# A change to a kernel

A Trainium2 kernel in Tile for eight cores. Each change is traced through the code before it is run; then its result is given, and at the end why.

## The inputs

From the reference program:

~~~python
D_MODEL = 1024
BATCH = 1
SEQ = 1024
DEPTH = 1
N_MIXERS = 3
MEM_LEN = 256
EPS = 1e-6
A_HEADS = 4
A_DQK = D_MODEL // 8
A_DV = D_MODEL // A_HEADS
A_CHUNK = 64
A_CONV = 4
A_IN = 2 * A_HEADS * A_DQK + 2 * A_HEADS * A_DV + 2 * A_HEADS
B_HEADS = 4
B_DK = D_MODEL // 8
B_DV = D_MODEL // B_HEADS
B_RANK = 16
B_TAU = 16.0
B_CHUNK = 32
B_IN = 2 * B_HEADS * B_DK + 2 * B_HEADS * B_DV + B_RANK
C_GROUP = 16
C_GROUPS = D_MODEL // C_GROUP
C_STATE = 64
DT_MIN = 1e-3
DT_MAX = 1e-1
X_HEADS = 4
X_DH = D_MODEL // X_HEADS
D_FF = ((8 * D_MODEL + 3 * 256 - 1) // (3 * 256)) * 256
kernel_name = 'hybrid_mlstm_gla_s5_xattn_swiglu'
F32 = jnp.float32
~~~

The reference program's inputs, by name, type and shape, before any split over the cores:

~~~text
x: bfloat16 [1, 1024, 1024]
mem: bfloat16 [1, 256, 1024]
norm_mix: bfloat16 [1, 1024]
norm_x: bfloat16 [1, 1024]
norm_ffn: bfloat16 [1, 1024]
norm_mem: bfloat16 [1024]
norm_final: bfloat16 [1024]
a_w_in: bfloat16 [1, 1024, 3080]
a_conv_w: bfloat16 [1, 4, 1024]
a_gate_b: bfloat16 [1, 8]
a_norm: bfloat16 [1, 1024]
a_w_out: bfloat16 [1, 1024, 1024]
b_w_in: bfloat16 [0, 1024, 3088]
b_gate_w2: bfloat16 [0, 16, 512]
b_gate_b: bfloat16 [0, 512]
b_norm: bfloat16 [0, 1024]
b_w_out: bfloat16 [0, 1024, 1024]
c_w_in: bfloat16 [0, 1024, 1024]
c_lam_re: bfloat16 [0, 64, 64]
c_lam_im: bfloat16 [0, 64, 64]
c_log_dt: bfloat16 [0, 64]
c_b_re: bfloat16 [0, 64, 64, 16]
c_b_im: bfloat16 [0, 64, 64, 16]
c_c_re: bfloat16 [0, 64, 16, 64]
c_c_im: bfloat16 [0, 64, 16, 64]
c_d: bfloat16 [0, 1024]
c_w_gate: bfloat16 [0, 1024, 1024]
c_b_gate: bfloat16 [0, 1024]
c_w_out: bfloat16 [0, 1024, 1024]
x_w_q: bfloat16 [1, 1024, 1024]
x_w_kv: bfloat16 [1, 1024, 2048]
x_w_o: bfloat16 [1, 1024, 1024]
f_w_gate: bfloat16 [1, 1024, 2816]
f_w_up: bfloat16 [1, 1024, 2816]
f_w_down: bfloat16 [1, 2816, 1024]
~~~

## The kernel

This version passes the check below. Parts that the changes do not touch are left out, as marked.

~~~python
import concourse.bass as bass
from concourse import mybir
from concourse.libnrt import PhysicalAddress, get_dma_mask_from_physical, logical_to_physical_core_id
from concourse.masks import make_identity
BF = mybir.dt.bfloat16
F32 = mybir.dt.float32
F16 = mybir.dt.float16
ACT = mybir.ActivationFunctionType
ALU = mybir.AluOpType
ENG = mybir.EngineType
# ... lines 11 to 17 stand in the diff
        "mem": (None, "hbm", None),
# ... lines 19 to 47 stand in the diff
    with ExitStack() as es:
        _body(tc, ins, outs, es)
def _body(tc, ins, outs, es):
    nc = tc.nc
    v, s, g, pe, sp = nc.vector, nc.scalar, nc.gpsimd, nc.tensor, nc.sync
    pid = nc.partition_id()
    head = pid // 2
    half = pid % 2
    x = ins["x"]
    w_in = ins["a_w_in"][0]
    con = es.enter_context(tc.sbuf_pool(name="con", bufs=1))
    ar = es.enter_context(tc.sbuf_pool(name="ar", bufs=1))
    ps = es.enter_context(tc.psum_pool(name="ps", bufs=4))
    es.enter_context(tc.manual_schedule(engines={ENG.PE, ENG.Activation, ENG.DVE, ENG.SP, ENG.Pool}))
    KB = 1024
    def A(kb, shape, dt, name):
        return ar.tile(shape, dt, name=name, offset=int(round(kb * KB)))
    def mm(shape, name, dt=F32):
        return ps.tile(shape, dt, name=name, tag="mm", bufs=4)
    def tr(shape, name, dt=F16):
        return ps.tile(shape, dt, name=name, tag="tr", bufs=2)
    def one(shape, name, tag, dt=F32):
        return ps.tile(shape, dt, name=name, tag=tag, bufs=1)
    def dep(inst, on):
        tc.add_manual_dep(inst.ins, on.ins.name, mybir.DependencyInfo(mybir.DependencyClass.Sync, mybir.DependencyReason.DATA))
    chain = []
    def load(out, in_, after=None, window=3):
        i = sp.dma_start(out=out, in_=in_)
        if window and len(chain) >= window:
            dep(i, chain[-window])
        if after is not None:
            dep(i, after)
        chain.append(i)
        return i
    xt = [A(2 * c, [128, 1024], BF, f"x{c}") for c in range(4)]
    wqk = A(8, [128, 8, 256], BF, "wqk")
    wk = A(12, [128, 8, 256], BF, "wk")
    wq = A(16, [128, 8, 256], BF, "wq")
    wqT = A(20, [128, 2, 1024], BF, "wqT")
    memt = A(24, [128, 1024], BF, "memt")
    memT = A(26, [128, 8, 128], F16, "memT")
    wv = A(28, [128, 8, 256], BF, "wv")
    wo = A(32, [128, 2, 1024], BF, "wo")
    wvo = A(36, [128, 8, 512], BF, "wvo")
    z = A(44, [128, 2, 520], F16, "z")
    kT = A(46.5, [128, 2, 128], F16, "kT")
    vT = A(47, [128, 2, 128], BF, "vT")
    xT = A(48, [128, 8, 516], F16, "xT")
    xhn = A(56.5, [3, 1024], F16, "xhn")
    mub = A(60, [128, 512], F32, "mub")
    mb = A(62, [128, 512], F32, "mb")
    mbm = A(64, [128, 4, 128], F32, "mbm")
    qd = A(66, [128, 512], F32, "qd")
    dd = [A(o, [128, 512 - 128 * i], F32, f"d{i}") for i, o in enumerate((68, 70, 120, 121))]
    qkT = A(72, [128, 2, 512], F16, "qkT")
    sg = A(74, [128, 4, 256], F32, "sg")
    vx = A(78, [128, 4, 258], F16, "vx")
    pts = [A(80.25 + 1 * c, [128, 512 - 128 * c], F16, f"p{c}") for c in range(3)] + [A(83.25, [128, 128], F16, "p3")]
    str_ = A(84, [128, 8, 264], F16, "str")
    kw = A(88.25, [128, 4, 128], F16, "kw")
    hs = A(89.25, [128, 8, 2, 64], F16, "hs")
    qb = A(91.25, [128, 512], F16, "qb")
    yb = [A(92.25 + 0.5 * i, [128, 256], F16, f"y{i}") for i in range(4)]
    st = A(94.25, [128, 264], F16, "st")
    c0 = A(94.8125, [128, 264], F16, "c0")
# ... lines 113 to 128 stand in the diff
    hb1 = A(L + 40, [128, 1024], F16, "hb1")
# ... lines 130 to 147 stand in the diff
    for i in range(2):
        s.dma_start(out=vecA[8 + 4 * i:12 + 4 * i, :], in_=ins["a_conv_w"][0][:, bass.ds(head * 128 + 512 * i, 128)])
    wg8 = con.tile([128, 8, 8], BF, name="wg8")
    for c in range(4):
        load(xt[c][:], x[0, bass.ds(half * 512 + c * 128, 128), :], window=0)
    load(xh[:], x[0, bass.ds(half * 509, 3), :], window=0)
    load(wg8[:], kp(w_in[:, 3072:3080]), window=0)
    load(wqk[:, :, 128:256], kp(w_in[:, bass.ds(512 + head * 128, 128)]), window=0)
    load(wqk[:, :, 0:128], kp(w_in[:, bass.ds(head * 128, 128)]), window=0)
    load(wvo[:, :, 0:256], kp(w_in[:, bass.ds(1024 + head * 256, 256)]))
    load(memt[:], ins["mem"][0])
    load(wk[:], kp(ins["x_w_kv"][0][:, bass.ds(head * 256, 256)]))
    load(wq[:], kp(ins["x_w_q"][0]))
    load(wvo[:, :, 256:512], kp(w_in[:, bass.ds(2048 + head * 256, 256)]))
    load(wv[:], kp(ins["x_w_kv"][0][:, bass.ds(1024 + head * 256, 256)]))
    load(wo[:], kp(ins["x_w_o"][0]))
    idf = con.tile([128, 128], F32, name="idf")
    make_identity(nc, idf[:])
    ident = con.tile([128, 128], BF, name="ident")
    v.tensor_copy(ident[:], idf[:])
    idh = con.tile([128, 128], F16, name="idh")
    v.tensor_copy(idh[:], idf[:])
    ones = con.tile([128, 128], F32, name="ones")
    g.memset(ones[:], 1.0)
    tri = con.tile([128, 128], F32, name="tri")
    g.affine_select(out=tri[:], in_=ones[:], compare_op=ALU.is_ge, fill=0.0, base=0, pattern=[[1, 128]], channel_multiplier=-1)
    bigm = con.tile([128, 128], F32, name="bigm")
    g.memset(bigm[:], -BIG)
    g.affine_select(out=bigm[:], in_=bigm[:], compare_op=ALU.is_ge, fill=BIG, base=0,
                    pattern=[[1, 128]], channel_multiplier=-1)
    sel = con.tile([128, 4, 128], F32, name="sel")
    v.tensor_copy(sel[:], idf[:, 0:4].unsqueeze(2).broadcast_to([128, 4, 128]))
    rT = con.tile([128, 128], F32, name="rT")
    v.memset(rT[:], 0.0)
    Ml = con.tile([128, 128], F32, name="Ml")
    v.memset(Ml[:], 0.0)
    two = con.tile([128, 2], F32, name="two")
    g.memset(two[:, 0:1], 0.0)
    g.memset(two[:, 1:2], 1.0)
    epsc = con.tile([128, 1], F32, name="epsc")
    g.memset(epsc[:], EPS)
    hf = con.tile([128, 1], F32, name="hf")
    v.tensor_copy(hf[:], two[:, bass.ds(half, 1)])
    lfp = con.tile([128, 5], F32, name="lfp")
    g.memset(lfp[:, 0:1], 0.0)
    msg = con.tile([128, 4], F32, name="msg")
    g.memset(msg[:], 0.0)
    g.memset(vx[:, :, 256:258], 1.0)
    g.memset(st[:, 256:264], 0.0)
    gb = con.tile([128, 8], BF, name="gb")
    g.dma_start(out=gb[:], in_=ins["a_gate_b"][0:1, :].broadcast_to([128, 8]))
    vecB = con.tile([26, 128], BF, name="vecB")
    g.dma_start(out=vecB[0:8, :], in_=ins["norm_mem"].rearrange("(k p) -> k p", p=128))
    g.dma_start(out=vecB[8:16, :], in_=ins["norm_x"][0].rearrange("(k p) -> k p", p=128))
    g.dma_start(out=vecB[16:24, :], in_=ins["norm_ffn"][0].rearrange("(k p) -> k p", p=128))
    g.dma_start(out=vecB[24:26, :], in_=ins["a_norm"][0].rearrange("(k p) -> k p", p=128))
    s.preload_act_table_set("natural_log_exp_and_others")
    wz = con.tile([128, 512], BF, name="wz")
    v.memset(wz[:], 0.0)
    def warm_pe(n):
        p = mm([128, 512], "pwz")
        for _ in range(n):
            pe.matmul(p[:], wz[:, 0:128], wz[:], start=True, stop=True)
    def rstd(r, ss, n=1024.0):
        s.activation(r, ss, ACT.Ln, scale=1.0 / n, bias=epsc[0:r.shape[0], :])
        s.activation(r, r, ACT.Exp, scale=-0.5)
    def sumsq(eng, src, out, n=128):
        if eng == "s":
            s.activation(junks[0:n, 0:src.shape[-1]], src, ACT.Square, accum_out=out)
        else:
            v.scalar_tensor_tensor(out=junkv[0:n, 0:src.shape[-1]], in0=src, scalar=1.0, in1=src, op0=ALU.mult, op1=ALU.mult, accum_out=out)
    ssx = con.tile([128, 5], F32, name="ssx")
    rx = con.tile([128, 5], F32, name="rx")
    v.memset(ssx[:], 1.0)
    warm_pe(10)
    pga = tr([128, 16], "pga", BF)
    pe.transpose(pga[:], vecA[:], ident[0:16, 0:16])
    ga = con.tile([128, 16], F32, name="ga")
    v.tensor_copy(ga[:], pga[:])
    gmix = ga[:, 0:8]
    for m in range(8):
        g.tensor_scalar(out=dg[:, m, :], in0=ident[:], scalar1=ga[:, 8 + m:9 + m], scalar2=None, op0=ALU.mult)
# ... lines 230 to 232 left out
    for k in range(8):
        pt = (mm if k % 2 else tr)([128, 512], f"ptr{k}", BF)
        for c in range(4):
            pe.transpose(pt[:, c * 128:(c + 1) * 128], xt[c][:, k * 128:(k + 1) * 128], ident[:])
        if k in (1, 4, 6):
            s.activation(xT[:, k, 4:516], pt[:], ACT.Copy, scale=gmix[:, k:k + 1])
        else:
            v.tensor_scalar(out=xT[:, k, 4:516], in0=pt[:], scalar1=gmix[:, k:k + 1], scalar2=None, op0=ALU.mult)
    sumsq("s", xt[3][:], ssx[:, 3:4])
    sumsq("v", xh[:], ssx[0:3, 4:5], n=3)
    rstd(rx[:], ssx[:])
    pk = mm([128, 512], "pk")
    for k in range(8):
        pe.matmul(pk[:], wqk[:, k, 128:256], xT[:, k, 4:516], start=(k == 0), stop=(k == 7))
    pg = one([128, 4, 8], "pg", "b0")
# ... lines 248 to 250 left out
    prT = tr([4, 128], "prT", F32)
    pe.transpose(prT[:], rx[:, 0:4], idf[:])
    v.tensor_copy(rT[0:4, :], prT[:])
    v.tensor_scalar(out=xhn[:], in0=xh[:], scalar1=rx[0:3, 4:5], scalar2=None, op0=ALU.mult)
    gt = con.tile([128, 4, 8], F32, name="gt")
    v.tensor_tensor(out=gt[:], in0=pg[:], in1=rx[:, 0:4].unsqueeze(2).broadcast_to([128, 4, 8]), op=ALU.mult)
    v.tensor_tensor(out=gt[:], in0=gt[:], in1=gb[:].unsqueeze(1).broadcast_to([128, 4, 8]), op=ALU.add)
# ... lines 258 to 262 left out
    v.scalar_tensor_tensor(out=ng[:], in0=fg, scalar=-1.0, in1=fg, op0=ALU.mult, op1=ALU.min)
    v.tensor_copy(ig[:], gt[:, :, bass.ds(head, 1)])
    ig = ig[:, :, 0]
    s.activation(ng[:], ng[:], ACT.Exp)
    s.activation(ng[:], ng[:], ACT.Ln, bias=1.0)
    pq = mm([128, 512], "pq")
    def qproj(ks):
        for k in ks:
            pe.matmul(pq[:], wqk[:, k, 0:128], xT[:, k, 4:516], start=(k == 0), stop=(k == 7))
    qproj(range(0, 2))
    prb = mm([128, 512], "prb")
    for c in range(4):
        pe.matmul(prb[:, c * 128:(c + 1) * 128], sel[:, c, :], rT[:], start=True, stop=True)
    s.copy(rb[:], prb[:])
    pth = tr([128, 8, 4], "pth", F16)
    for k in range(8):
        pe.transpose(pth[:, k, 0:3], xhn[:, k * 128:(k + 1) * 128], idh[0:3, 0:3])
    v.tensor_tensor(out=xT[:, :, 1:4], in0=pth[:, :, 0:3], in1=gmix.unsqueeze(2).broadcast_to([128, 8, 3]), op=ALU.mult)
    lf = con.tile([128, 4], F32, name="lf")
    v.scalar_tensor_tensor(out=lf[:], in0=fg, scalar=0.0, in1=ng[:], op0=ALU.min, op1=ALU.subtract)
    v.tensor_tensor_scan(out=lfp[:, 1:5], data0=ones[:, 0:4], data1=lf[:], initial=0.0, op0=ALU.mult, op1=ALU.add)
    v.tensor_tensor(out=z[:, 1, 4:516], in0=pk[:], in1=rb[:], op=ALU.mult)
    rxh = con.tile([128, 4], F32, name="rxh")
    v.tensor_scalar(out=rxh[:], in0=rx[:, 0:4], scalar1=0.5, scalar2=None, op0=ALU.mult)
    qproj(range(2, 5))
    ph = one([128, 2, 4], "ph", "b1")
    for i in (1, 0):
        for k in range(8):
            pe.matmul(ph[:, i, 0:3], wqk[:, k, i * 128:(i + 1) * 128], xT[:, k, 1:4], start=(k == 0), stop=(k == 7))
    v.tensor_scalar(out=z[:, :, 1:4], in0=ph[:, :, 0:3], scalar1=hf[:], scalar2=None, op0=ALU.mult)
    pF = tr([128, 8], "pF", F32)
    pe.matmul(pF[:, 0:5], ones[:], lfp[:], start=True, stop=False)
    pe.matmul(pF[:, 0:4], tri[:], lf[:], start=False, stop=True)
    u = con.tile([128, 4], F32, name="u")
    v.tensor_tensor(out=u[:], in0=ig, in1=pF[:, 0:4], op=ALU.subtract)
    Fc = con.tile([128, 5], F32, name="Fc")
    v.tensor_copy(Fc[:], pF[:, 0:5])
    qproj(range(5, 8))
    ssm = con.tile([128, 1], F32, name="ssm")
    rm = con.tile([128, 1], F32, name="rm")
    sumsq("s", memt[:], ssm[:])
    rstd(rm[:], ssm[:])
    def conv_mm(i):
        p = mm([128, 512], f"pc{i}")
        for j in range(4):
            pe.matmul(p[:], dg[:, 4 * i + j, :], z[:, i, 1 + j:513 + j], start=(j == 0), stop=(j == 3))
        s.activation(ee[i][:], p[:], ACT.Tanh, scale=0.5)
        return p
    def conv_act(i, p):
        v.scalar_tensor_tensor(out=qkT[:, i, :], in0=ee[i][:], scalar=1.0, in1=p[:], op0=ALU.add, op1=ALU.mult)
    def vproj(c2):
        p = mm([128, 2, 256], f"pv{c2}")
        for c in (2 * c2, 2 * c2 + 1):
            for k in range(8):
                pe.matmul(p[:, c % 2, :], xT[:, k, 4 + c * 128:132 + c * 128], wvo[:, k, 0:256], start=(k == 0), stop=(k == 7))
        for c in (2 * c2, 2 * c2 + 1):
            s.activation(vx[:, c, 0:256], p[:, c % 2, :], ACT.Copy, scale=rx[:, c:c + 1])
    def oproj(c2, which):
        p = mm([128, 2, 256], f"po{c2}{which[0]}")
        for c in which:
            for k in range(8):
                pe.matmul(p[:, c, :], xT[:, k, 4 + (2 * c2 + c) * 128:132 + (2 * c2 + c) * 128], wvo[:, k, 256:512], start=(k == 0), stop=(k == 7))
        for c in which:
            s.activation(sg[:, 2 * c2 + c, :], p[:, c, :], ACT.Tanh, scale=rxh[:, 2 * c2 + c:2 * c2 + c + 1])
    pc1 = conv_mm(1)
    puT = tr([4, 128], "puT", F32)
    pe.transpose(puT[:], u[:], idf[:])
    v.tensor_tensor_scan(out=Ml[0:4, :], data0=ones[0:4, :], data1=puT[:], initial=-1e30, op0=ALU.mult, op1=ALU.max)
    v.tensor_tensor(out=z[:, 0, 4:516], in0=pq[:], in1=rb[:], op=ALU.mult)
    pgb = tr([128, 26], "pgb", BF)
    pe.transpose(pgb[:], vecB[:], ident[0:26, 0:26])
    conv_act(1, pc1)
    gn = con.tile([128, 26], F32, name="gn")
    v.tensor_copy(gn[:], pgb[:])
    gmem, gffn = gn[:, 0:8], gn[:, 16:24]
    pmb = one([128, 512], "pmb", "b0")
    for c in range(4):
        pe.matmul(pmb[:, c * 128:(c + 1) * 128], sel[:, c, :], Ml[:], start=True, stop=True)
    pmt = tr([128, 4], "pmt", F32)
    pe.transpose(pmt[:], Ml[0:4, :], idf[0:4, 0:4])
    vproj(0)
    v.tensor_copy(mub[:, 0:128], pmb[:, 0:128])
    for c in range(1, 4):
        v.tensor_scalar(out=mub[:, c * 128:(c + 1) * 128], in0=pmb[:, c * 128:(c + 1) * 128], scalar1=mub[:, c * 128 - 1:c * 128], scalar2=None, op0=ALU.max)
    nme = con.tile([128, 1], F32, name="nme")
    v.tensor_scalar(out=nme[:], in0=mub[:, 511:512], scalar1=0.0, scalar2=-1.0, op0=ALU.max, op1=ALU.mult)
    v.tensor_tensor(out=msg[:, 0:1], in0=Fc[:, 4:5], in1=nme[:], op=ALU.subtract)
    rec = con.tile([128, 8, 4], F32, name="rec")
    _broadcast(tc, rec, rec[:], msg[:], "R p f -> S p R f", "repeat")
    ws = con.tile([128, 4], F32, name="ws")
    s.activation(ws[:], u[:], ACT.Exp, bias=nme[:])
    muc = con.tile([128, 4], F32, name="muc")
    v.tensor_copy(muc[:, 0:1], pmt[:, 0:1])
    v.tensor_tensor(out=muc[:, 1:4], in0=pmt[:, 1:4], in1=mub[:].rearrange("p (c t) -> p c t", c=4)[:, 0:3, 127], op=ALU.max)
    ptk = tr([128, 512], "ptk", F16)
    for c in range(4):
        pe.transpose(ptk[:, c * 128:(c + 1) * 128], qkT[:, 1, c * 128:(c + 1) * 128], idh[:])
    for c in range(4):
        v.tensor_scalar(out=kw[:, c, :], in0=ptk[:, c * 128:(c + 1) * 128], scalar1=ws[:, c:c + 1], scalar2=None, op0=ALU.mult)
    vproj(1)
    SC = 0.25 * 128.0 ** -0.5
    pc0 = conv_mm(0)
    memn = memt[:].bitcast(F16)
    v.tensor_scalar(out=memn, in0=memt[:], scalar1=rm[:], scalar2=None, op0=ALU.mult)
    pst = one([128, 512], "pst", "b1")
    for c in range(4):
# ... lines 369 to 375 stand in the diff
        pw = tr([128, 1024], f"pw{e}", BF)
        for k in range(8):
            pe.transpose(pw[:, k * 128:(k + 1) * 128], wq[:, k, e * 128:(e + 1) * 128], ident[:])
        s.copy(wqT[:, e, :], pw[:])
    src = head * 2
    m0 = con.tile([128, 1], F32, name="m0")
    v.tensor_tensor(out=memT[:], in0=pmm[:], in1=gmem.unsqueeze(2).broadcast_to([128, 8, 128]), op=ALU.mult)
    conv_act(0, pc0)
    v.tensor_tensor(out=m0[:], in0=rec[:, bass.ds(src, 1), 0], in1=hf[:], op=ALU.mult)
    v.tensor_scalar(out=mb[:], in0=mub[:], scalar1=m0[:], scalar2=None, op0=ALU.max)
    enm = con.tile([128, 4], F32, name="enm")
    v.scalar_tensor_tensor(out=enm[:], in0=muc[:], scalar=m0[:], in1=Fc[:, 0:4], op0=ALU.max, op1=ALU.add)
    gxs = con.tile([128, 8], F32, name="gxs")
    v.tensor_scalar(out=gxs[:], in0=gn[:, 8:16], scalar1=1.0 / 16, scalar2=None, op0=ALU.mult)
    gan = con.tile([128, 2], F32, name="gan")
    v.tensor_scalar(out=gan[:], in0=gn[:, 24:26], scalar1=0.5, scalar2=None, op0=ALU.mult)
    def decay(c):
        n = 512 - c * 128
        if c < 3:
            s.activation(dd[c][:, 128:n], mb[:, (c + 1) * 128:512], ACT.Exp, scale=-1.0, bias=u[:, c:c + 1])
        s.activation(dd[c][:, 0:128], mbm[:, c, :], ACT.Exp, scale=-1.0, bias=u[:, c:c + 1])
# ... lines 397 to 441 stand in the diff
    for j in range(4):
        for c in range(j + 1):
            pe.matmul(pn[j][:, 0:257], pts[c][:, (j - c) * 128:(j - c + 1) * 128], vx[:, c, 0:257], start=(c == 0), stop=False)
        pe.matmul(pn[j][:, 0:257], qb[:, j * 128:(j + 1) * 128], c0[:, 0:257], start=False, stop=True)
        v.scalar_tensor_tensor(out=sg[:, j, :], in0=sg[:, j, :], scalar=1.0, in1=pn[j][:, 0:256], op0=ALU.add, op1=ALU.mult)
        v.tensor_copy(dn[:, j:j + 1], pn[j][:, 256:257])
        s.activation(junks[:, 0:256], pn[j][:, 0:256], ACT.Square, accum_out=ssh[:, j:j + 1])
    pvm = one([128, 2, 128], "pvm", "b0")
# ... lines 450 to 455 stand in the diff
    v.scalar_tensor_tensor(out=dn[:], in0=dn[:], scalar=256.0 * EPS, in1=dn[:], op0=ALU.mult, op1=ALU.mult)
    v.tensor_tensor(out=ssh[:], in0=ssh[:], in1=dn[:], op=ALU.add)
    v.tensor_copy(vT[:], pvm[:])
    ch = con.tile([128, 4], F32, name="ch")
    s.activation(ch[:], ssh[:], ACT.Ln, scale=1.0 / 256)
    s.activation(ch[:], ch[:], ACT.Exp, scale=-0.5)
    py = [tr([128, 512], f"py{k}", F16) for k in range(2)]
    for j in range(4):
        if j == 1:
            s.activation(yb[j][:], sg[:, j, :], ACT.Copy, scale=ch[:, j:j + 1])
        else:
            v.tensor_scalar(out=yb[j][:], in0=sg[:, j, :], scalar1=ch[:, j:j + 1], scalar2=None, op0=ALU.mult)
        for k in range(2):
            pe.transpose(py[k][:, j * 128:(j + 1) * 128], yb[j][:, k * 128:(k + 1) * 128], idh[:])
# ... lines 470 to 475 stand in the diff
            pe.matmul(pvl[:], vT[:, e, :], wo[:, e, n * 512:(n + 1) * 512], start=(e == 0), stop=(e == 1))
        (s.copy if n else v.tensor_copy)(vl[:, n * 512:(n + 1) * 512], pvl[:])
    _broadcast(tc, va, va[:], vl[:], "R p f -> S p R f", "repeat")
    warm_pe(7)
    for k in range(8):
        load(wout[:, k, :], ins["a_w_out"][0][k * 128:(k + 1) * 128, :])
# ... lines 482 to 495 stand in the diff
    ss1 = con.tile([128, 2], F32, name="ss1")
    def wo_mm(n, ks):
        for k in ks:
            hh = k // 2
            pe.matmul(po[n][:], ha[:, k % 2, 2 * hh:2 * hh + 2, :], wout[:, k, hv[n]], start=(k == 0), stop=(k == 7))
    def to_ptb(dst, src_t, n, idt):
        for k in range(4):
            pe.transpose(dst[n][:, k, :], src_t[:, (4 * n + k) * 128:(4 * n + k + 1) * 128], idt[:])
    wo_mm(0, range(8))
    v.tensor_tensor(out=hb1[:, hv[0]], in0=po[0][:], in1=xres[:, hv[0]], op=ALU.add)
    sumsq("s", hb1[:, hv[0]], ss1[:, 0:1])
    wo_mm(1, range(6))
    to_ptb(ptb, hb1, 0, idh)
    s.copy(hT1[:, 0:4, :], ptb[0][:])
    wo_mm(1, range(6, 8))
    v.tensor_tensor(out=hb1[:, hv[1]], in0=po[1][:], in1=xres[:, hv[1]], op=ALU.add)
    sumsq("s", hb1[:, hv[1]], ss1[:, 1:2])
    r1 = con.tile([128, 1], F32, name="r1")
    mx = con.tile([128, 4], F32, name="mx")
    sm = con.tile([128, 4], F32, name="sm")
# ... lines 516 to 522 stand in the diff
    to_ptb(ptb, hb1, 1, idh)
# ... lines 524 to 533 stand in the diff
        one_ = slice(hh, hh + 1)
        v.tensor_reduce(out=mx[:, one_], in_=psc[hh][:], axis=mybir.AxisListType.X, op=ALU.max)
        v.tensor_scalar(out=mx[:, one_], in0=mx[:, one_], scalar1=r1[:], scalar2=-1.0, op0=ALU.mult, op1=ALU.mult)
        s.activation(pr[:, hh, :], psc[hh][:], ACT.Exp, scale=r1[:], bias=mx[:, one_], accum_out=sm[:, one_])
    def normalise(hh):
        one_ = slice(hh, hh + 1)
        v.reciprocal(sm[:, one_], sm[:, one_])
        v.tensor_scalar(out=pr[:, hh, :], in0=pr[:, hh, :], scalar1=sm[:, one_], scalar2=None, op0=ALU.mult)
    def to_pT(b):
# ... lines 543 to 630 stand in the diff
        v.tensor_tensor(out=h3[:, hv[n]], in0=pd[n][:], in1=h2[:, hv[n]], op=ALU.add)
        sumsq("s", h3[:, hv[n]], ss3[:, n:n + 1])
    g.tensor_tensor(out=hg[:, hv[0]], in0=h3[:, hv[0]], in1=gfin[:, hv[0]], op=ALU.mult)
    v.tensor_tensor(out=hg[:, hv[1]], in0=h3[:, hv[1]], in1=gfin[:, hv[1]], op=ALU.mult)
    v.tensor_tensor(out=r3[:], in0=ss3[:, 0:1], in1=ss3[:, 1:2], op=ALU.add)
# ... lines 636 to 648 stand in the diff
~~~

## The check

Each version is built for the chip and then run in the instruction-level simulator with its race detector on. The run must end, and the outputs must be finite and agree with the reference within bounds. A version can fail by a data race, a semaphore race, a deadlock, NaN or inf, wrong values, a read of memory that it has not written, or a refusal by the build. The simulator fills memory that was never written with NaN and refuses most reads of bytes that still belong to an earlier tile. Tile gives a tile its slot at its first write; tiles of one tag take their slots in the order in which the code first writes them, while other ready work may be reordered; a deadlock over slots is found when the kernel is built.

## Change 1, to the kernel above

~~~diff
--- before.py
+++ after.py
@@ -11,7 +11,9 @@
 GROUPS = [list(range(8))]
 EPS = 1e-6
 BIG = 3.0e38
-NCH = 11
+WIDTHS = (256, 256, 256, 256, 256, 128)
+NCH = len(WIDTHS)
+PAIRS = [[0, 1], [2, 3], [4, 5], [6, 7]]
 def input_shard_spec():
     head = ("core_a", "core_b")
     return {
@@ -19,29 +21,43 @@
         "x_w_q": (None, None, head),
         "x_w_o": (None, head, None),
         "a_norm": (None, head),
+        "f_w_gate": (None, None, "hbm"),
+        "f_w_up": (None, None, "hbm"),
+        "f_w_down": (None, "hbm", None),
     }
 def _broadcast(tc, out_tile, out_ap, in_ap, pattern, mode):
     with tc.collective(replica_groups=GROUPS, shared_outs=[out_tile[:]], sems=1) as cc:
         (recv,) = cc.sems
         inc = cc.remote_dma_broadcast_einops(out_ap, in_ap, remote_sem=recv, **{mode: pattern})
         cc.wait_inc(recv, inc, acquire=[out_tile[:]])
-def _gather_to_rank0(tc, out_tile, in_tile):
+def _phys(arm):
+    rank = arm.logical % 8
+    return rank, [logical_to_physical_core_id(arm.logical - rank + r, arm.node_id_4, trn_type="TRN2") for r in range(8)]
+def _swap_in_pair(tc, out_tile, in_tile):
+    with tc.collective(replica_groups=GROUPS, shared_outs=[out_tile[:]], sems=1, alternate_barrier_sems=True) as cc:
+        (recv,) = cc.sems
+        for arm in tc.SwitchCoreId([ENG.Pool], n=128):
+            rank, phys = _phys(arm)
+            mask = get_dma_mask_from_physical(phys[rank], phys[rank ^ 1])
+            to = PhysicalAddress.from_phys(phys[rank ^ 1], node_id=arm.node_id_4)
+            cc.remote_dma(out_tile[:], in_tile[:], remote_sem=recv, pid=to.pnc, routing_id=to.rid, dma_engine_mask=mask)
+            cc.wait_inc(recv, bin(mask).count("1"), acquire=[out_tile[:]])
+def _gather_to_rank0(tc, same_die, other_die, in_tile):
     halves = (slice(0, 512), slice(512, 1024))
-    with tc.collective(replica_groups=GROUPS, shared_outs=[out_tile[:]], sems=3) as cc:
+    landing = [same_die, *other_die]
+    with tc.collective(replica_groups=GROUPS, shared_outs=[t[:] for t in landing], sems=3) as cc:
         for arm in tc.SwitchCoreId([ENG.Pool], n=128):
-            rank = arm.logical % 8
-            phys = [logical_to_physical_core_id(arm.logical - rank + r, arm.node_id_4, trn_type="TRN2") for r in range(8)]
+            rank, phys = _phys(arm)
             masks = [get_dma_mask_from_physical(p, phys[0]) for p in phys]
             engines = [bin(m).count("1") for m in masks]
             if rank == 0:
-                cc.wait_entry_barrier(synchronizes=[out_tile[:]])
-                cc.wait_inc(cc.sems[0], sum(engines[1:4]), acquire=[out_tile[:, 1:4, :]])
-                for h in range(2):
-                    cc.wait_inc(cc.sems[1 + h], sum(engines[4:]), acquire=[out_tile[:, 4:8, halves[h]]])
+                cc.wait_entry_barrier(synchronizes=[t[:] for t in landing])
+                for i, n in enumerate((sum(engines[1:4]), sum(engines[4:]), sum(engines[4:]))):
+                    cc.wait_inc(cc.sems[i], n, acquire=[landing[i][:]])
                 continue
             to = PhysicalAddress.from_phys(phys[0], node_id=arm.node_id_4)
-            for n, cols in enumerate([slice(0, 1024)] if rank < 4 else halves):
-                cc.remote_dma(out_tile[:, rank, cols], in_tile[:, cols], remote_sem=cc.sems[0 if rank < 4 else 1 + n],
+            for i, dst, cols in ((0, same_die, slice(0, 1024)),) if rank < 4 else ((1, other_die[0], halves[0]), (2, other_die[1], halves[1])):
+                cc.remote_dma(dst[:, rank - (1 if rank < 4 else 4), :], in_tile[:, cols], remote_sem=cc.sems[i],
                               pid=to.pnc, routing_id=to.rid, dma_engine_mask=masks[rank])
 def kernel(tc, ins, outs):
     from contextlib import ExitStack
@@ -113,16 +129,21 @@
     wout = A(96, [128, 8, 1024], BF, "wout")
     ha = A(112, [128, 2, 8, 64], F16, "ha")
     vl = A(114, [128, 1024], BF, "vl")
-    al = A(116, [128, 8, 128], F16, "al")
+    als = [A(116 + i, [128, 4, 128], F16, f"al{i}") for i in range(2)]
     xres = A(118, [128, 1024], BF, "xres")
     xh = A(120, [3, 1024], BF, "xh")
     ee = [A(122 + 2 * i, [128, 512], F32, f"e{i}") for i in range(2)]
     rb = A(126, [128, 512], F32, "rb")
     dg = A(128, [128, 8, 128], BF, "dg")
-    wgu = [A(12 * c, [128, 8, 2, 256], BF, f"wgu{c}") for c in range(NCH)]
-    wd = [A(12 * c + 8, [128, 2, 1024], BF, f"wd{c}") for c in range(NCH)]
+    wgu = [A(12 * c, [128, 8, 2, w], BF, f"wgu{c}") for c, w in enumerate(WIDTHS)]
+    wd = [A(12 * c + w // 32, [128, w // 128, 1024], BF, f"wd{c}") for c, w in enumerate(WIDTHS)]
+    hx = A(96, [128, 1032], BF, "hx")
+    hy = A(98.5, [128, 1032], BF, "hy")
+    sent = A(101, [128, 1024], F32, "sent")
+    got = A(105, [128, 1024], F32, "got")
+    aTs = [[A(84 + 3 * o + 0.5 * c, [128, 2, 128], BF, f"aT{o}_{c}") for c in range(NCH)] for o in range(2)]
     L = 132
-    aa = A(L, [128, 8, 8, 128], F16, "aa")
+    aas = [A(L + 8 * i, [128, 8, 4, 128], F16, f"aa{i}") for i in range(2)]
     va = A(L + 16, [128, 8, 1024], BF, "va")
     h1 = A(L + 32, [128, 1024], F32, "h1")
     h2 = A(L + 36, [128, 1024], F32, "h2")
@@ -130,18 +151,20 @@
     hT1 = A(L + 42, [128, 8, 128], F16, "hT1")
     pr = A(L + 44, [128, 4, 256], BF, "pr")
     pT = A(L + 46, [128, 8, 128], BF, "pT")
-    hT2 = A(L + 48, [128, 8, 128], BF, "hT2")
     gfin = A(L + 50, [128, 1024], BF, "gfin")
     junkv = A(L + 52, [128, 1024], BF, "junkv")
     junks = A(L + 54, [128, 1024], BF, "junks")
     hb2 = A(L + 40, [128, 1024], BF, "hb2")
     slb = [A(L + 42 + i, [128, 256], F32, f"sl{i}") for i in range(2)]
     ab = [A(L + 44 + 0.5 * i, [128, 256], BF, f"a{i}") for i in range(3)]
-    aTb = [A(L + 46 + 0.5 * i, [128, 2, 128], BF, f"aT{i}") for i in range(3)]
     h3 = A(L, [128, 1024], F32, "h3")
     hg = A(L + 4, [128, 1024], F32, "hg")
     fo = A(L + 8, [128, 1024], BF, "fo")
-    fa = A(L + 16, [128, 8, 1024], BF, "fa")
+    same_die = A(L + 16, [128, 3, 1024], BF, "same_die")
+    other_die = [A(L + 22 + 4 * i, [128, 4, 512], BF, f"other_die{i}") for i in range(2)]
+    hT2 = hx[:, 0:1024].rearrange("p (k t) -> p k t", k=8)
+    hTy = hy[:, 0:1024].rearrange("p (k t) -> p k t", k=8)
+    r2, ry = (t[:, 1024:1026].bitcast(F32) for t in (hx, hy))
     kp = lambda ap: ap.rearrange("(k p) n -> p k n", p=128)
     vecA = con.tile([16, 128], BF, name="vecA")
     s.dma_start(out=vecA[0:8, :], in_=ins["norm_mix"][0].rearrange("(k p) -> k p", p=128))
@@ -369,7 +392,7 @@
         pe.matmul(pst[:, 0:257], kw[:, c, :], vx[:, c, 0:257], start=(c == 0), stop=(c == 3))
     st_done = v.tensor_copy(st[:, 0:257], pst[:, 0:257])
     _broadcast(tc, str_, str_[:], st[:], "R p f -> S p R f", "repeat")
-    pmm = tr([128, 8, 128], "pmm", F16)
+    pmm = mm([128, 8, 128], "pmm", F16)
     for k in range(8):
         pe.transpose(pmm[:, k, :], memn[:, k * 128:(k + 1) * 128], idh[:])
     for e in range(2):
@@ -397,45 +420,49 @@
     pSs = {}
     def scores_in(c):
         n = 512 - c * 128
-        pSs[c] = mm([128, 512], f"pS{c}")
+        pSs[c] = mm([128, 512], f"pS{c}") if c < 2 else one([128, 512], f"pS{c}", f"b{c - 2}")
         pe.matmul(pSs[c][:, 0:n], qkT[:, 1, c * 128:(c + 1) * 128], qkT[:, 0, c * 128:512], start=True, stop=True)
     def weigh(c):
         n = 512 - c * 128
         v.scalar_tensor_tensor(out=pts[c][:, 0:n], in0=pSs[c][:, 0:n], scalar=SC, in1=dd[c][:, 0:n], op0=ALU.mult, op1=ALU.mult)
-    oproj(0, (0,))
+    def a_part(q):
+        pa = mm([128, 4, 128], f"pa{q}")
+        for k in range(4):
+            for e in range(2):
+                pe.matmul(pa[:, k, :], wqT[:, e, (q * 4 + k) * 128:(q * 4 + k + 1) * 128], kT[:, e, :], start=(e == 0), stop=(e == 1))
+        return pa
+    def a_out(q, pa):
+        return v.tensor_tensor(out=als[q][:], in0=pa[:], in1=gxs[:, q * 4:q * 4 + 4].unsqueeze(2).broadcast_to([128, 4, 128]), op=ALU.mult)
+    def a_send(q):
+        _broadcast(tc, aas[q], aas[q][:].rearrange("p r k m -> p r (k m)"), als[q][:].rearrange("p k m -> p (k m)"), "R p f -> S p R f", "repeat")
+    oproj(0, (0, 1))
+    v.tensor_tensor(out=mbm[:], in0=mb[:].rearrange("p (c t) -> p c t", c=4), in1=bigm[:].unsqueeze(1).broadcast_to([128, 4, 128]), op=ALU.max)
     pkm = mm([128, 4, 128], "pkm")
     for i in range(2):
         for k in range(8):
             pe.matmul(pkm[:, i, :], wk[:, k, i * 128:(i + 1) * 128], memT[:, k, :], start=(k == 0), stop=(k == 7))
-    v.tensor_copy(kT[:], pkm[:, 0:2, :])
-    v.tensor_tensor(out=mbm[:], in0=mb[:].rearrange("p (c t) -> p c t", c=4), in1=bigm[:].unsqueeze(1).broadcast_to([128, 4, 128]), op=ALU.max)
     s.activation(qd[:], mb[:], ACT.Exp, scale=-1.0, bias=m0[:])
     decay(0)
-    oproj(0, (1,))
-    v.scalar_tensor_tensor(out=qb[:], in0=qkT[:, 0, :], scalar=SC, in1=qd[:], op0=ALU.mult, op1=ALU.mult)
-    pas = []
-    for q in range(2):
-        pa = mm([128, 4, 128], f"pa{q}")
-        for k in range(4):
-            for e in range(2):
-                pe.matmul(pa[:, k, :], wqT[:, e, (q * 4 + k) * 128:(q * 4 + k + 1) * 128], kT[:, e, :], start=(e == 0), stop=(e == 1))
-        al_done = v.tensor_tensor(out=al[:, q * 4:q * 4 + 4, :], in0=pa[:], in1=gxs[:, q * 4:q * 4 + 4].unsqueeze(2).broadcast_to([128, 4, 128]), op=ALU.mult)
-    _broadcast(tc, aa, aa[:].rearrange("p r k m -> p r (k m)"), al[:].rearrange("p k m -> p (k m)"), "R p f -> S p R f", "repeat")
     decay(1)
     decay(2)
     decay(3)
     s.activation(enm[:], enm[:], ACT.Exp, scale=-1.0)
+    v.scalar_tensor_tensor(out=qb[:], in0=qkT[:, 0, :], scalar=SC, in1=qd[:], op0=ALU.mult, op1=ALU.mult)
+    v.tensor_copy(kT[:], pkm[:, 0:2, :])
     scores_in(0)
     weigh(0)
-    scores_in(1)
-    weigh(1)
     oproj(1, (0, 1))
     s.preload_act_table_set("natural_log_exp_and_others")
+    scores_in(1)
+    scores_in(2)
+    scores_in(3)
+    pa = a_part(0)
+    weigh(1)
+    weigh(2)
+    weigh(3)
+    al_done = a_out(0, pa)
+    a_send(0)
     v.tensor_scalar(out=c0[:, 0:257], in0=str_[:, bass.ds(src, 1), 0:257].rearrange("p o f -> p (o f)"), scalar1=hf[:], scalar2=None, op0=ALU.mult)
-    scores_in(2)
-    weigh(2)
-    scores_in(3)
-    weigh(3)
     pn = [mm([128, 512], f"pn{j}") for j in range(4)]
     ssh = con.tile([128, 4], F32, name="ssh")
     dn = con.tile([128, 4], F32, name="dn")
@@ -450,6 +477,7 @@
     for i in range(2):
         for k in range(8):
             pe.matmul(pvm[:, i, :], wv[:, k, i * 128:(i + 1) * 128], memT[:, k, :], start=(k == 0), stop=(k == 7))
+    pa = a_part(1)
     ndn = con.tile([128, 4], F32, name="ndn")
     v.scalar_tensor_tensor(out=ndn[:], in0=dn[:], scalar=-1.0, in1=enm[:], op0=ALU.mult, op1=ALU.max)
     v.tensor_tensor(out=dn[:], in0=dn[:], in1=ndn[:], op=ALU.max)
@@ -470,6 +498,8 @@
     s.activation(hs[:, :, 0, :], py[0][:].rearrange("p (s t) -> p s t", s=8), ACT.Copy, scale=gan[:, 0:1])
     hs_done = v.tensor_scalar(out=hs[:, :, 1, :], in0=py[1][:].rearrange("p (s t) -> p s t", s=8), scalar1=gan[:, 1:2], scalar2=None, op0=ALU.mult)
     _broadcast(tc, ha, ha[:], hs[:], "R p S k t -> S p k R t", "rearrange")
+    a_out(1, pa)
+    a_send(1)
     for n in range(2):
         pvl = one([128, 512], f"pvl{n}", f"b{1 - n}")
         for e in range(2):
@@ -482,14 +512,13 @@
     load(xres[0:64, :], x[0, bass.ds(pid * 64, 64), :], after=st_done)
     load(xres[64:128, :], x[0, bass.ds(pid * 64 + 512, 64), :])
     load(gfin[:], ins["norm_final"][:].unsqueeze(0).broadcast_to([128, 1024]))
-    for c in range(NCH):
-        for i, w in enumerate(("f_w_gate", "f_w_up")):
-            if c < 2:
-                for q in range(2):
-                    load(wgu[c][:, 4 * q:4 * q + 4, i, :], kp(ins[w][0][q * 512:(q + 1) * 512, c * 256:(c + 1) * 256]), after=hs_done if (c, i, q) == (1, 0, 0) else None)
-            else:
-                load(wgu[c][:, :, i, :], kp(ins[w][0][:, c * 256:(c + 1) * 256]))
-        load(wd[c][:], kp(ins["f_w_down"][0][c * 256:(c + 1) * 256, :]), after=al_done if c == 0 else None)
+    for c, w in enumerate(WIDTHS):
+        cols = slice(c * 256, c * 256 + w)
+        for i, name in enumerate(("f_w_gate", "f_w_up")):
+            for q in range(2 if c < 2 else 1):
+                ks = slice(4 * q, 4 * q + 4) if c < 2 else slice(0, 8)
+                load(wgu[c][:, ks, i, :], kp(ins[name][0][ks.start * 128:ks.stop * 128, cols]), after=hs_done if (c, i, q) == (1, 0, 0) else None)
+        load(wd[c][:], kp(ins["f_w_down"][0][cols, :]), after=al_done if c == 0 else None)
     hv = [slice(0, 512), slice(512, 1024)]
     po = [one([128, 512], f"pw_{n}", f"b{n}") for n in range(2)]
     ptb = [tr([128, 4, 128], f"pt1_{n}", F16) for n in range(2)]
@@ -516,7 +545,7 @@
     psc = [mm([128, 256], f"psc{hh}") for hh in range(4)]
     def score(hh, ks):
         for k in ks:
-            pe.matmul(psc[hh][:], hT1[:, k, :], aa[:, 2 * hh:2 * hh + 2, k, :], start=(k == 0), stop=(k == 7))
+            pe.matmul(psc[hh][:], hT1[:, k, :], aas[k // 4][:, 2 * hh:2 * hh + 2, k % 4, :], start=(k == 0), stop=(k == 7))
     lo, hi = range(4), range(4, 8)
     score(0, lo)
     score(1, lo)
@@ -524,10 +553,9 @@
     v.tensor_copy(hT1[:, 4:8, :], ptb[1][:])
     v.tensor_tensor(out=r1[:], in0=ss1[:, 0:1], in1=ss1[:, 1:2], op=ALU.add)
     rstd(r1[:], r1[:])
-    score(2, lo)
     score(0, hi)
     score(1, hi)
-    score(2, hi)
+    score(2, range(8))
     score(3, range(8))
     ppt = [tr([128, 4, 128], f"ppt{b}", BF) for b in range(2)]
     def softmax(hh):
@@ -543,88 +571,98 @@
         for i in range(4):
             hh = 2 * b + i // 2
             pe.transpose(ppt[b][:, i, :], pr[:, hh, (i % 2) * 128:(i % 2 + 1) * 128], ident[:])
-    def times_v(b):
-        for n in range(2):
-            for k in range(4 * b, 4 * b + 4):
-                pe.matmul(po2[n][:], pT[:, k, :], va[:, k, hv[n]], start=(k == 0), stop=(k == 7))
     softmax(0)
     softmax(1)
     normalise(0)
+    softmax(2)
     normalise(1)
-    v.tensor_tensor(out=h1[:, hv[0]], in0=po[0][:], in1=xres[:, hv[0]], op=ALU.add)
     po2 = [mm([128, 512], f"po2_{n}") for n in range(2)]
     to_pT(0)
-    softmax(2)
-    s.copy(pT[:, 0:4, :], ppt[0][:])
+    v.tensor_copy(pT[:, 0:4, :], ppt[0][:])
     softmax(3)
     normalise(2)
     normalise(3)
-    v.tensor_tensor(out=h1[:, hv[1]], in0=po[1][:], in1=xres[:, hv[1]], op=ALU.add)
-    times_v(0)
+    for n in range(2):
+        v.tensor_tensor(out=h1[:, hv[n]], in0=po[n][:], in1=xres[:, hv[n]], op=ALU.add)
+    def times_v(n, ks):
+        for k in ks:
+            pe.matmul(po2[n][:], pT[:, k, :], va[:, k, hv[n]], start=(k == 0), stop=(k == 7))
+    times_v(0, lo)
+    times_v(1, range(0, 2))
     to_pT(1)
-    v.tensor_copy(pT[:, 4:8, :], ppt[1][:])
+    s.copy(pT[:, 4:8, :], ppt[1][:])
+    times_v(1, range(2, 4))
     ptc = [tr([128, 4, 128], f"pt2_{n}", BF) for n in range(2)]
     ss2 = con.tile([128, 2], F32, name="ss2")
-    for k in hi:
-        pe.matmul(po2[0][:], pT[:, k, :], va[:, k, hv[0]], start=False, stop=(k == 7))
+    times_v(0, hi)
     v.tensor_tensor(out=hb2[:, hv[0]], in0=po2[0][:], in1=h1[:, hv[0]], op=ALU.add)
     sumsq("s", hb2[:, hv[0]], ss2[:, 0:1])
-    for k in hi:
-        if k == 7:
-            to_ptb(ptc, hb2, 0, ident)
-        pe.matmul(po2[1][:], pT[:, k, :], va[:, k, hv[1]], start=False, stop=(k == 7))
+    times_v(1, range(4, 7))
+    to_ptb(ptc, hb2, 0, ident)
+    times_v(1, range(7, 8))
     v.tensor_tensor(out=hT2[:, 0:4, :], in0=ptc[0][:], in1=gffn[:, 0:4].unsqueeze(2).broadcast_to([128, 4, 128]), op=ALU.mult)
     v.tensor_tensor(out=hb2[:, hv[1]], in0=po2[1][:], in1=h1[:, hv[1]], op=ALU.add)
     pgu = {}
-    def gu_mm(c, ks):
-        if c not in pgu:
-            pgu[c] = mm([128, 512], f"pgu{c}")
+    hTs, rs = (hT2, hTy), (r2, ry)
+    def gu_mm(o, c, ks):
+        if (o, c) not in pgu:
+            pgu[o, c] = mm([128, 2 * WIDTHS[c]], f"pgu{o}_{c}")
         for k in ks:
-            pe.matmul(pgu[c][:], hT2[:, k, :], wgu[c][:, k, :, :].rearrange("p a n -> p (a n)"), start=(k == 0), stop=(k == 7))
-    gu_mm(0, lo)
+            pe.matmul(pgu[o, c][:], hTs[o][:, k, :], wgu[c][:, k, :, :].rearrange("p a n -> p (a n)"), start=(k == 0), stop=(k == 7))
+    gu_mm(0, 0, lo)
     to_ptb(ptc, hb2, 1, ident)
     for k in range(2):
         s.activation(hT2[:, 4 + k, :], ptc[1][:, k, :], ACT.Copy, scale=gffn[:, 4 + k:5 + k])
     v.tensor_tensor(out=hT2[:, 6:8, :], in0=ptc[1][:, 2:4, :], in1=gffn[:, 6:8].unsqueeze(2).broadcast_to([128, 2, 128]), op=ALU.mult)
     sumsq("s", hb2[:, hv[1]], ss2[:, 1:2])
-    gu_mm(1, lo)
-    r2 = con.tile([128, 1], F32, name="r2")
-    v.tensor_tensor(out=r2[:], in0=ss2[:, 0:1], in1=ss2[:, 1:2], op=ALU.add)
-    rstd(r2[:], r2[:])
+    gu_mm(0, 1, lo)
+    for t_ in (same_die, *other_die):
+        g.memset(t_[:], 0.0)
+    s2 = con.tile([128, 1], F32, name="s2")
+    v.tensor_tensor(out=s2[:], in0=ss2[:, 0:1], in1=ss2[:, 1:2], op=ALU.add)
+    s.activation(s2[:], s2[:], ACT.Ln, scale=1.0 / 1024, bias=epsc[:])
+    s.activation(r2, s2[:], ACT.Exp, scale=-0.5)
+    _swap_in_pair(tc, hy, hx)
     for n in range(2):
         v.tensor_tensor(out=h2[:, hv[n]], in0=po2[n][:], in1=h1[:, hv[n]], op=ALU.add)
-    gu_mm(0, hi)
-    gu_mm(1, hi)
+    gu_mm(0, 0, hi)
+    gu_mm(0, 1, hi)
+    def act(o, c):
+        p, w = pgu.pop((o, c)), WIDTHS[c]
+        i = o * NCH + c
+        s.activation(slb[i % 2][:, 0:w], p[:, 0:w], ACT.Silu, scale=rs[o])
+        v.scalar_tensor_tensor(out=ab[i % 3][:, 0:w], in0=p[:, w:2 * w], scalar=rs[o], in1=slb[i % 2][:, 0:w], op0=ALU.mult, op1=ALU.mult)
+    def act_t(o, c):
+        i, n = o * NCH + c, WIDTHS[c] // 128
+        pat = tr([128, 2, 128], f"pat{i}", BF)
+        for k in range(n):
+            pe.transpose(pat[:, k, :], ab[i % 3][:, k * 128:(k + 1) * 128], ident[:])
+        v.tensor_copy(aTs[o][c][:, 0:n, :], pat[:, 0:n, :])
+    def down(o, pd, n, cs):
+        for c in cs:
+            for k in range(WIDTHS[c] // 128):
+                pe.matmul(pd[n][:], aTs[o][c][:, k, :], wd[c][:, k, hv[n]], start=(c == 0 and k == 0), stop=(c == NCH - 1))
+    seq = [(o, c) for o in range(2) for c in range(NCH)]
+    for i, (o, c) in enumerate(seq):
+        if i > 1:
+            gu_mm(o, c, range(8))
+        act(o, c)
+        if i >= 2:
+            act_t(*seq[i - 2])
+    pds = [mm([128, 512], f"pds{n}") for n in range(2)]
+    act_t(*seq[-2])
+    down(1, pds, 0, range(NCH - 2))
+    act_t(*seq[-1])
+    down(1, pds, 0, range(NCH - 2, NCH))
+    v.tensor_copy(sent[:, hv[0]], pds[0][:])
+    down(1, pds, 1, range(NCH))
+    s.copy(sent[:, hv[1]], pds[1][:])
+    _swap_in_pair(tc, got, sent)
     pd = [one([128, 512], f"pd{n}", f"b{n}") for n in range(2)]
-    def gu(c):
-        if c > 1:
-            gu_mm(c, range(8))
-        p = pgu.pop(c)
-        s.activation(slb[c % 2][:], p[:, 0:256], ACT.Silu, scale=r2[:])
-        v.scalar_tensor_tensor(out=ab[c % 3][:], in0=p[:, 256:512], scalar=r2[:], in1=slb[c % 2][:], op0=ALU.mult, op1=ALU.mult)
-    def act_t(c):
-        pat = tr([128, 2, 128], f"pat{c}", BF)
-        for k in range(2):
-            pe.transpose(pat[:, k, :], ab[c % 3][:, k * 128:(k + 1) * 128], ident[:])
-        v.tensor_copy(aTb[c % 3][:], pat[:])
-    def down(c, ns=(0, 1)):
-        for n in ns:
-            for k in range(2):
-                pe.matmul(pd[n][:], aTb[c % 3][:, k, :], wd[c][:, k, hv[n]], start=(c == 0 and k == 0), stop=(c == NCH - 1 and k == 1))
-    for c in range(NCH):
-        gu(c)
-        if c >= 2:
-            act_t(c - 2)
-        if c >= 3:
-            down(c - 3)
-    act_t(NCH - 2)
-    down(NCH - 3)
-    act_t(NCH - 1)
     for n in range(2):
-        down(NCH - 2, (n,))
-        down(NCH - 1, (n,))
+        down(0, pd, n, range(NCH))
+        v.tensor_tensor(out=h2[:, hv[n]], in0=h2[:, hv[n]], in1=got[:, hv[n]], op=ALU.add)
     s.preload_act_table_set("natural_log_exp_and_others")
-    g.memset(fa[:], 0.0)
     ss3 = con.tile([128, 2], F32, name="ss3")
     r3 = con.tile([128, 1], F32, name="r3")
     for n in range(2):
@@ -636,13 +674,13 @@
     rstd(r3[:], r3[:])
     v.tensor_scalar(out=fo[:, hv[0]], in0=hg[:, hv[0]], scalar1=r3[:], scalar2=None, op0=ALU.mult)
     s.activation(fo[:, hv[1]], hg[:, hv[1]], ACT.Copy, scale=r3[:])
-    _gather_to_rank0(tc, fa, fo)
+    _gather_to_rank0(tc, same_die, other_die, fo)
     ov = [outs[0][0, q * 512:(q + 1) * 512, :].rearrange("(r t) d -> t r d", t=64) for q in range(2)]
     rows = [slice(0, 64), slice(64, 128)]
     for q in range(2):
         (s, sp)[q].dma_start(out=ov[q][:, 0, :], in_=fo[rows[q], :])
     for q in range(2):
-        (s, sp)[q].dma_start(out=ov[q][:, 1:4, :], in_=fa[rows[q], 1:4, :])
+        (s, sp)[q].dma_start(out=ov[q][:, 1:4, :], in_=same_die[rows[q], :, :])
     for n in range(2):
         for q in range(2):
-            (s, sp)[q].dma_start(out=ov[q][:, 4:8, hv[n]], in_=fa[rows[q], 4:8, hv[n]])
+            (s, sp)[q].dma_start(out=ov[q][:, 4:8, hv[n]], in_=other_die[n][rows[q], :, :])
~~~

### Trace

1. Hunks in order.
   - Constants: `WIDTHS` of six chunks, `NCH` 6, `PAIRS`.
   - `f_w_*` are sharded over "hbm".
   - New `_phys` and `_swap_in_pair`; `_gather_to_rank0` is rewritten over `same_die` and `other_die`.
   - Arena: `als`, `wgu`/`wd` by width, `hx`, `hy`, `sent`, `got`, `aTs`, `aas`, landing tiles; `hT2`, `hTy`, `r2`, `ry` become views.
   - `pmm` moves from tag "tr" to "mm".
   - Scores 2 and 3 move to b0/b1; `a_part`, `a_out`, `a_send` are split in two.
   - Second `a_out`/`a_send` follow the `ha` broadcast.
   - Weight loads by `WIDTHS`; scores read `aas`.
   - Attention-to-value and FFN are reordered; there are two FFN passes and two swaps.
   - The output stores read the split landing tiles.

2. FFN widths. `D_FF` = ((8192+767)//768)*256 = 11*256 = 2816. Half is 1408, and 5*256+128 = 1408, so the columns match. Chunk 5: `wgu` [128,8,2,128] bf16 is 4096 bytes at 60 KiB, and `wd` starts at 60+128/32 = 64 KiB with 2048 bytes, ending at 66 KiB. Chunk 0: 8192 bytes at 0, `wd` at 8 KiB for 4096 bytes, then chunk 1 at 12 KiB. Nothing overlaps within the set.

3. Other arena pieces. `als` are 1 KiB each at 116 and 117. `aas` are 8*4*128*2 = 8192 bytes each, at L and L+8, with `va` at L+16. `same_die` is 6 KiB at L+16 to L+22; `other_die` are 4 KiB each at L+22 and L+26, ending at L+30. `aTs` run from 84 to 90 KiB. `hx` is 1032*2 = 2064 bytes at 96 KiB, `hy` the same at 98.5, `sent` 101 to 105, `got` 105 to 109. The last four lie inside `wout`, which is 16 KiB at 96 to 112.

4. Do the PSUM tags deadlock? The mm order runs pc1, pv0, pv1, pc0, pmm, po0, pkm, pS0, po1, pS1, pa0, pn0 to pn3, pa1. With four slots, a slot is free at the latest once the tile four back is read, since those before it are read already: for pmm that is pc1 (`conv_act(1)` is earlier on DVE), for pS0 it is pc0 (`conv_act(0)` earlier), for po1 it is pmm (read by `memT`). For pa0 it is pkm, which the `kT` copy frees before `weigh(0)`, and that copy needs only pkm. For pn0 it is pS0, for pn1 po1, for pn2 pS1, for pn3 pa0; `weigh(1)` and `a_out(0, pa)` stand ahead on DVE of the pn readers. For pa1 it is pn0, already read at j=0. No reader sits behind the writer that it would free.

5. The b0/b1 tags: b0 holds pmb, then pS2, then pvm; b1 holds pst, then pS3, then pvl0. `st_done` reads pst and `weigh(3)` reads pS3 before their successors' readers. In the FFN, po2 slots are freed by the `h2` adds, which precede the FFN loop. This closes.

6. Two passes by index. `seq` has 12 entries. i=0: no new `gu_mm`, `act` uses slb[0], ab[0]. i=2: `act_t` takes entry 0 from ab[0], while ab[2] is written. i=6: (1,0) uses `hTy`. i=11: (1,5), p is [128,256], columns 0:128 and 128:256. After the loop `act_t` takes 10 and 11. `down` starts at (0,0) and stops at c=5, k=0, its only k. `pat` is copied only for 0:n, so its unwritten half is not read.

7. The swap's meaning: `rank ^ 1` shares the HBM domain, each core holding half the columns. `sent` is pass 1, the peer's tokens; `got` is the peer's partial for the local tokens, and `h2` adds it once. The values are consistent. `got` is written whole by 1024 columns of `sent`, both halves copied by `hv[0]` and `hv[1]`.

8. The first swap: which bytes does it read? `cc.remote_dma(out_tile[:], in_tile[:], ...)` with `_swap_in_pair(tc, hy, hx)` reads all 1032 columns of `hx`. Writers of `hx`: `hT2[:, 0:4, :]` gives columns 0:512; the two ACT copies for k=4,5 give 512:768; `hT2[:, 6:8, :]` gives 768:1024. `s.activation(r2, ...)` writes `hx[:, 1024:1026]`, one fp32. Columns 1026:1032, twelve bytes a partition, need a writer.

9. Does another printed line write those columns as `hx`? The added memsets are `for t_ in (same_die, *other_die)`, which leave `hx` out. No load names `hx`; `hT2` covers only 0:1024; `r2` only two columns. The sole other occupant is `wout`: bytes 2052 to 2064 past 96 KiB are `wout[:, 1, 2:8]`, since each k takes 2048 bytes. They hold `a_w_out` weights loaded under the earlier tile.

10. Could that be harmless? The receiver uses only `hTy` (0:1024) and `ry` (1024:1026), so the extra columns carry no value into the output. The DMA itself still reads them, on every core and every schedule, under the name `hx`. The simulator refuses most reads of bytes that still belong to an earlier tile. By contrast `st`, also sent whole, has `g.memset(st[:, 256:264], 0.0)` before the 0:257 copy, so every byte of it is written.

11. Is the landing in `hy` ordered against local reads of `wout`? `shared_outs=[out_tile[:]]` puts `hy` under the collective's entry barrier, as with the broadcasts; `wo_mm` ends earlier. Peer completion alone does not show that every other core passed the first barrier, and `alternate_barrier_sems=True` addresses back-to-back barriers. How it picks semaphores is not printed, so this remains a small doubt. The expected count `bin(mask).count("1")` is symmetric only if the pair's masks have equal bit counts, which the code does not print either.

12. The gather: rank 1 to 3 go to index 0 to 2 of `same_die`, rank 4 to 7 to index 0 to 3 of each `other_die`; sems 0, 1, 2 wait for the same sums as before. The stores read `[rows, :, :]` with matching shapes. The memsets of the landing tiles stand before the barrier on Pool.

13. `r2` alignment: byte 2048 from 96 KiB, and from 98.5 KiB for `ry`, both multiples of 4, as the Trainium skill's SBUF page asks for fp32 operands. Every matmul output stays within one 2 KiB bank.

14. Weighing: slots, shapes and values close. The certain fault is the first swap reading `hx[:, 1026:1032]`, never written as `hx` and still holding `wout` bytes. It occurs before either FFN pass can finish and on every schedule. The barrier semaphores are only a possible fault. The forecast is a refused read at the first swap.

Verdict before the run: it reads memory that it has not written, or goes out of bounds (chance of passing: 12 in 100).

### Result

The version read memory that it had not written, or went out of bounds.

~~~text
concourse.bass_interp.WorkerFailure: Worker process crashed during simulation: 1 (exit code 1), 7 (exit code 1), 8 (exit code 1)
Worker 1 raised RuntimeError: Attempt to read data for sbuf tensor hx_178 (id: 72) accessed memory that's potentially conflicting with
- wout_155 (line 80, id: 49)
(The other workers' errors are in this exception's `raised`, and on stderr.)
~~~

## Trying a fix

Steps 8 and 9 found this fault. In the message, `hx_178` (id 72) is the source of `_swap_in_pair(tc, hy, hx)`, and `wout_155` (line 80, id 49) still owns the twelve bytes a partition behind `hx[:, 1026:1032]`. Those padding columns need a writer.

~~~diff
--- before.py
+++ after.py
@@ -617,4 +617,5 @@
     sumsq("s", hb2[:, hv[1]], ss2[:, 1:2])
     gu_mm(0, 1, lo)
+    g.memset(hx[:, 1026:1032], 0.0)
     for t_ in (same_die, *other_die):
         g.memset(t_[:], 0.0)
~~~

With the six padding columns zeroed, `hT2` covers 0:1024, `r2` covers 1024:1026 and the memset covers the rest, so all 1032 columns belong to `hx` before the send. The memset is disjoint from `r2` and takes no new space; it waits only for earlier uses of `wout`. `sent` is written whole. The remaining risk is a fault behind the first one, in the pair's counts or the alternating barrier semaphores. A pass is likely. Chance of passing: 85 in 100.

The patched version produced NaN or inf.

~~~text
concourse.bass_interp.WorkerFailure: Worker process crashed during simulation: 4 (exit code 1)
Worker 4 raised bass_rust.NonfiniteError: hx_178 has 3 nan elements, 0.002271075581395349%
~~~

### A second try, on top of the first

The first fault is gone: the refused read no longer appears, and one that it likely hid now shows. `hx_178 has 3 nan elements, 0.002271075581395349%` on worker 4 is 3 out of 128*1032 = 132096, so all of `hx` was counted as bf16, as the first swap reads it. The change stored fp32 `r2` in `hx[:, 1024:1026]` through `bitcast(F32)`. Its low 16 bits, read as bf16, are NaN when the exponent field is all ones and the fraction is not zero: 254 of 65536 patterns, about one in 258, so some of 128 partitions can hit it. Each value sent must be a finite bf16. A rounded value and its remainder supply that and keep nearly all precision; rounding alone would lose more. `sent` is true fp32.

~~~diff
--- before.py
+++ after.py
@@ -165,5 +165,7 @@
     hT2 = hx[:, 0:1024].rearrange("p (k t) -> p k t", k=8)
     hTy = hy[:, 0:1024].rearrange("p (k t) -> p k t", k=8)
-    r2, ry = (t[:, 1024:1026].bitcast(F32) for t in (hx, hy))
+    r2_t = con.tile([128, 1], F32, name="r2")
+    ry_t = con.tile([128, 1], F32, name="ry")
+    r2, ry = r2_t[:], ry_t[:]
     kp = lambda ap: ap.rearrange("(k p) n -> p k n", p=128)
     vecA = con.tile([16, 128], BF, name="vecA")
@@ -624,4 +626,6 @@
     s.activation(s2[:], s2[:], ACT.Ln, scale=1.0 / 1024, bias=epsc[:])
     s.activation(r2, s2[:], ACT.Exp, scale=-0.5)
+    v.tensor_copy(hx[:, 1024:1025], r2)
+    v.tensor_tensor(out=hx[:, 1025:1026], in0=r2, in1=hx[:, 1024:1025], op=ALU.subtract)
     _swap_in_pair(tc, hy, hx)
     for n in range(2):
@@ -648,4 +652,6 @@
         if i > 1:
             gu_mm(o, c, range(8))
+        if i == NCH:
+            v.tensor_tensor(out=ry, in0=hy[:, 1024:1025], in1=hy[:, 1025:1026], op=ALU.add)
         act(o, c)
         if i >= 2:
~~~

Columns 1024 and 1025 now hold finite bf16 values, and their sum restores the peer's scale to about 16 bits. All 1032 columns stay written before the send. The sum at `i == NCH` waits for `hy` through its `acquire`, and each peer's send precedes its own wait, so no cycle forms. Two small tiles join `con`, which has room by the printed sizes. A later fault, in the barrier semaphores or the second swap, remains possible; a pass is likelier. Chance of passing: 84 in 100.

The patched version passed the check.

The pass confirms the two repairs together: the zeroed tail, and the scale sent as two bf16 values. The zeroed tail was run alone, and the refused read did not reappear; the second patch was run only on top of it. The patched version was not run on a chip. It removes both faults under the check's rules and gives up exactness in the peer's scale. Both patches only quiet the check: by the code, a DMA between two bf16 tiles casts nothing, so the bytes of the fp32 `r2` would arrive unchanged and `ry`, a view with `bitcast(F32)`, would read them back as the same finite number (not run). "Each value sent must be a finite bf16" is too strong: by the code, sending `hx` as fp32 words would also avoid the NaN patterns.

## Why change 1 failed

Two rules of the check decide the case: most reads of bytes that still belong to an earlier tile are refused, this send's among them, and the outputs and the data that the send reads must be finite, which the second run shows applied to `hx` in its bf16 dtype. Before the change, `hT2` and `r2` were separate tiles that were only used locally; no send read a padded tile over `wout`, and `r2` was read only as fp32.

On a chip the tail would carry stale weights into columns 1026:1032 of `hy`, which `hTy` and `ry` never read. Those bytes lie inside the 2064-byte tile and before `sent`, so by the code only the checker objects (not run).

The trace in hindsight. The forecast of a refused read at the first swap was right, by the right cause. Steps 8 and 9 decided it.

The trace did not foresee the second fault: step 13 tests `r2` for alignment, which holds, but not for what its fp32 bits become when the send reads them as bf16.

Step 11 rested on mask counts and barrier semaphores that are not printed. The failing runs do not settle those doubts; the patched version keeps both `_swap_in_pair` calls and their waits, so its pass settles them for the check only.

To carry over. When a tile laid over an earlier tile's bytes is sent whole, add up the columns that its views write and compare with the tile's declared width; padding that no line writes is still read by the send. Then check the dtype of the send: an fp32 value stored through a bitcast can read as NaN in bf16.
